# A change to a kernel

A Trainium2 kernel in Tile for eight cores. Each change is traced through the code before it is run; then its result is given, and at the end why.

## The inputs

From the reference program:

~~~python
D_MODEL = 1024
BATCH = 1
SEQ = 512
DEPTH = 1
N_HEADS = 8
HEAD_DIM = 64
ATTN_WIDTH = N_HEADS * HEAD_DIM
MOBA_BLOCK = 256
MOBA_TOPK = 3
Q_CHUNK = 128
POOL_WINDOWS = (2, 4, 8, 16)
N_POOL_GROUPS = len(POOL_WINDOWS)
POOL_WIDTH = D_MODEL // 2
POOL_GROUP_IN = POOL_WIDTH // N_POOL_GROUPS
POOL_GROUP_OUT = D_MODEL // N_POOL_GROUPS
N_BRANCHES = 2
IN_PROJ_WIDTH = 3 * ATTN_WIDTH + POOL_WIDTH + N_BRANCHES * D_MODEL
N_EXPERT_GROUPS = 4
EXPERTS_PER_GROUP = 8
N_EXPERTS = N_EXPERT_GROUPS * EXPERTS_PER_GROUP
TOP_K_INNER = 2
EXPERT_HIDDEN = 256
N_ADA = 6
EPS = 1e-6
kernel_name = "hybrid_moba_pool_hiermoe_adaln"
_drawn_inputs = setup_float32
def setup_float32(seed: int = 0) -> dict:
    key = jax.random.key(0)
    ks = jax.random.split(key, 24)
    f32 = jnp.float32
    L, D = DEPTH, D_MODEL
    def nrm(k, shape, s):
        return jax.random.normal(k, shape, f32) * s
    return {
        "x": nrm(ks[0], (BATCH, SEQ, D), 1.0),
        "c": nrm(ks[1], (BATCH, D), 1.0),
        "w_ada": nrm(ks[2], (L, D, N_ADA * D), 0.5 * D ** -0.5),
        "b_ada": nrm(ks[3], (L, N_ADA * D), 0.01),
        "norm1": 1.0 + nrm(ks[4], (L, D), 0.05),
        "w_in": nrm(ks[5], (L, D, IN_PROJ_WIDTH), D ** -0.5),
        "q_norm": 1.0 + nrm(ks[6], (L, HEAD_DIM), 0.05),
        "k_norm": 1.0 + nrm(ks[7], (L, HEAD_DIM), 0.05),
        "w_attn_up": nrm(ks[8], (L, ATTN_WIDTH, D), ATTN_WIDTH ** -0.5),
        "w_pool": nrm(ks[9], (L, N_POOL_GROUPS, POOL_GROUP_IN, POOL_GROUP_OUT), POOL_GROUP_IN ** -0.5),
        "pool_scale": 1.0 + nrm(ks[10], (L, D), 0.1),
        "w_out": nrm(ks[11], (L, D, D), D ** -0.5),
        "norm2": 1.0 + nrm(ks[12], (L, D), 0.05),
        "w_router_g": nrm(ks[13], (L, D, N_EXPERT_GROUPS), D ** -0.5),
        "b_router_g": nrm(ks[14], (L, N_EXPERT_GROUPS), 0.01),
        "w_router_e": nrm(ks[15], (L, D, N_EXPERTS), D ** -0.5),
        "b_router_e": nrm(ks[16], (L, N_EXPERTS), 0.01),
        "w1": nrm(ks[17], (L, N_EXPERT_GROUPS, EXPERTS_PER_GROUP, D, EXPERT_HIDDEN), D ** -0.5),
        "w3": nrm(ks[18], (L, N_EXPERT_GROUPS, EXPERTS_PER_GROUP, D, EXPERT_HIDDEN), D ** -0.5),
        "w2": nrm(ks[19], (L, N_EXPERT_GROUPS, EXPERTS_PER_GROUP, EXPERT_HIDDEN, D), EXPERT_HIDDEN ** -0.5),
    }
def setup_float32(seed=0):
    import zlib
    import numpy as np
    out = dict(_drawn_inputs(seed))
    spreads = {}
    factors = {'b_ada': 4.5,
     'norm1': 5.324,
     'q_norm': 8.0,
     'k_norm': 8.0,
     'pool_scale': 3.319,
     'norm2': 3.939,
     'b_router_g': 8.0,
     'b_router_e': 8.0}
    for name, (base, spread) in spreads.items():
        noise = np.random.default_rng([zlib.crc32(name.encode()), seed]).standard_normal(out[name].shape)
        drawn = base * np.exp(spread * noise) if base else spread * noise
        out[name] = __import__('jax').numpy.asarray(drawn.astype(out[name].dtype))
    for name, factor in factors.items():
        out[name] = (out[name] * factor).astype(out[name].dtype)
    return out
def setup_inputs():
    return {k: jnp.asarray(v).astype(jnp.bfloat16) for k, v in setup_float32(0).items()}
~~~

## The kernel

This version passes the check below. Lines that stand in the diff are not repeated here, as marked.

~~~python
import numpy as np
import ml_dtypes
from concourse import mybir
import concourse.bass as bass
F = mybir.dt.float32
BF = mybir.dt.bfloat16
FR = mybir.dt.float32r
H = mybir.dt.float16
U32 = mybir.dt.uint32
ALU = mybir.AluOpType
ACT = mybir.ActivationFunctionType
AX = mybir.AxisListType
ALL = [list(range(8))]
EIGHT = ("core_a", "core_b", "hbm")
EPS = 1e-6
NEG = -1e30
def input_shard_spec():
    grp = ("core_a", "core_b")
    return {
        "w_ada": (None, EIGHT, None),
        "c": (None, EIGHT),
        "pool_scale": (None, EIGHT),
        "w_pool": (None, grp, None, "hbm"),
        "w1": (None, grp, "hbm", None, None),
        "w3": (None, grp, "hbm", None, None),
        "w2": (None, grp, "hbm", None, None),
    }
def _consts():
    p = np.arange(128)
    cb = np.zeros((128, 768), np.float32)
    cb[:, 0:128] = np.eye(128)
    cb[:, 128:256] = np.where(p[None, :] > p[:, None], NEG, 0.0)
    cb[:, 256:384] = np.where(p[:, None] > p[None, :], NEG, 0.0)
    cb[:, 384:512] = (p[:, None] % 64) < (p[None, :] % 64)
    cb[:, 512:576] = np.arange(64)[None, :] + 1
    cb[:, 640:768] = 1.0
    cf = np.zeros((128, 512 + 32 + 8), np.float32)
    cf[:, 0:512] = np.arange(512)[None, :]
    cf[:, 512:544] = np.arange(32)[None, :]
    cf[:, 544:552] = 64 * np.arange(8)[None, :] + (p[:, None] % 64)
    tab = np.zeros((8, 24), np.float32)
    for i in range(8):
        g = i // 2
        w = 2 ** (g + 1)
        tab[i, 0:4] = [1.0 if j <= g else 0.0 for j in range(4)]
        tab[i, 4] = 1.0 / w
        tab[i, 8:24] = 1.0 / np.minimum(np.arange(16) + 1, w)
    return cb.astype(ml_dtypes.bfloat16), cf, tab
def kernel(tc, ins, outs):
    nc = tc.nc
    V, S, G, T, SY = nc.vector, nc.scalar, nc.gpsimd, nc.tensor, nc.sync
    out = outs[0]
    cbn, cfn, tabn = _consts()
# ... lines 54 to 161 stand in the diff
                T.matmul(ps[:, j, :], wada[:, (c0 + j) * 128:(c0 + j + 1) * 128], chl[:], start=True, stop=True)
            part = st([128, n], F, "part" + nm)
            V.tensor_reduce(part[:], ps[:], axis=AX.X, op=ALU.add)
            every = st([128, 8, n], F, "evm" + nm)
            with tc.collective(replica_groups=ALL, shared_outs=[every[:]], sems=1) as cc:
# ... lines 167 to 178 stand in the diff
            for k2 in range(2):
# ... lines 180 to 202 stand in the diff
                T.matmul(ps[:], win[:, k, o:o + 128], hh[:, k, :], start=(k == 0), stop=False)
# ... lines 204 to 228 stand in the diff
                T.matmul(vz[:, i, :], hh[:, k, i * 128:(i + 1) * 128], win[:, k, 128:192], start=(k == 0), stop=False)
# ... lines 230 to 275 stand in the diff
        G.memset(sbt[:, 0:16], 0.0)
        src = p32
        for j, dst in enumerate((sa, sbt, sa, sbt)):
            sh = 1 << j
            V.scalar_tensor_tensor(dst[:, 16:528], src[:, 16 - sh:528 - sh], tab[:, j:j + 1], src[:, 16:528],
                                   op0=ALU.mult, op1=ALU.add)
            src = dst
        pl = et([128, 512], F, "pl")
        V.scalar_tensor_tensor(pl[:, 16:512], src[:, 32:528], tab[:, 4:5], p32[:, 32:528], op0=ALU.mult, op1=ALU.subtract)
        V.tensor_tensor(pl[:, 0:16], src[:, 16:32], tab[:, 8:24], op=ALU.mult)
        V.tensor_tensor(pl[:, 0:16], pl[:, 0:16], p32[:, 16:32], op=ALU.subtract)
        plh = et([128, 512], BF, "plh")
        pll = et([128, 512], BF, "pll")
        S.copy(plh[:], pl[:])
        V.tensor_tensor(pll[:], pl[:], plh[:], op=ALU.subtract)
# ... lines 291 to 417 stand in the diff
        ei = st([128, 8], U32, "ei")
        V.max_index(out=ei[:], in_max=e8[:], in_values=elf)
        eif = st([128, 2], F, "eif")
        V.tensor_copy(eif[:], ei[:, 0:2])
        eneg = st([128, 1], F, "eneg")
        V.tensor_scalar(eneg[:], e8[:, 0:1], -1.0, None, op0=ALU.mult)
        ex = st([128, 1], F, "ex")
        S.activation(ex[:], e8[:, 1:2], ACT.Exp, bias=eneg[:, 0:1])
        w12 = st([128, 2], F, "w12")
        V.scalar_tensor_tensor(w12[:, 0:1], ex[:], 1.0, gsum[:], op0=ALU.add, op1=ALU.mult)
        V.reciprocal(w12[:, 0:1], w12[:, 0:1])
        V.tensor_tensor(w12[:, 1:2], w12[:, 0:1], ex[:], op=ALU.mult)
        cm = st([128, 32], F, "cm")
        cm2 = st([128, 32], F, "cm2")
        V.tensor_scalar(cm[:], iota32, eif[:, 0:1], w12[:, 0:1], op0=ALU.is_equal, op1=ALU.mult)
        V.tensor_scalar(cm2[:], iota32, eif[:, 1:2], w12[:, 1:2], op0=ALU.is_equal, op1=ALU.mult)
        V.tensor_tensor(cm[:], cm[:], cm2[:], op=ALU.add)
        cg = st([128, 8, 4], F, "cg")
        with tc.collective(replica_groups=ALL, shared_outs=[cg[:]], sems=1) as cc:
            (recv,) = cc.sems
            inc = cc.remote_dma_broadcast_einops(cg[:], cm[:], remote_sem=recv, rearrange="R p (S e) -> S p R e")
            cc.wait_inc(recv, inc, acquire=[cg[:]])
        ind = st([128, 8, 4], BF, "ind")
        V.tensor_scalar(ind[:], cg[:], 0.0, None, op0=ALU.is_gt)
        posp = bank((128, 8, 4), F, "posp")
        T.matmul(posp[:], tri2[0:64, :], ind[0:64], start=True, stop=False)
        for r in range(7):
            T.matmul(posp[:, r + 1:8, :], onesb[0:64, :], ind[0:64, r:r + 1, :].to_broadcast([64, 7 - r, 4]),
                     start=False, stop=(r == 6))
        pos = st([128, 8, 4], BF, "pos")
        V.scalar_tensor_tensor(pos[:], posp[:], 1.0, ind[:], op0=ALU.add, op1=ALU.mult)
        val = st([128, 8, 5], H, "val")
        V.tensor_copy(val[:, :, 0:4], cg[:])
        V.tensor_copy(val[:, :, 4:5], tokid.unsqueeze(2))
        oh = lt([128, 8, 4, 64], BF, "oh")
        for r in range(8):
            V.tensor_tensor(oh[:, r], pos[:, r, :].unsqueeze(2).to_broadcast([128, 4, 64]),
                            iota1.unsqueeze(1).to_broadcast([128, 4, 64]), op=ALU.is_equal)
        gb = [bank((128, 2, 256), F, "gb") for _ in range(4)]
        for j in range(4):
            for r in range(8):
                for dh in range(2):
                    T.matmul(gb[dh * 2 + j // 2][:, j % 2, :], hg[dh * 64:dh * 64 + 64, r, j * 128:(j + 1) * 128],
                             oh[dh * 64:dh * 64 + 64, r].rearrange("p a b -> p (a b)"), start=(r == 0), stop=(r == 7))
        xg = lt([128, 8, 256], BF, "xg")
        for j in range(4):
            for dh in range(2):
                (S.copy if dh else V.tensor_copy)(xg[:, dh * 4 + j, :], gb[dh * 2 + j // 2][:, j % 2, :])
        slp = bank((128, 2, 5), F, "slp")
        for pr in range(2):
            for r in range(8):
                T.matmul(slp[:, pr, :], oh[0:64, r, 2 * pr:2 * pr + 2, :].rearrange("p a b -> p (a b)"), val[0:64, r, :],
                         start=(r == 0), stop=(r == 7))
        sl = st([128, 2, 2], F, "sl")
        for pr in range(2):
            V.tensor_copy(sl[:, pr, 0:1], slp[:, pr, 4:5])
            for q in range(2):
                V.tensor_scalar(sl[q * 64:q * 64 + 64, pr, 1:2], slp[q * 64:q * 64 + 64, pr, 2 * pr + q:2 * pr + q + 1],
                                0.5, None, op0=ALU.mult)
        sm = lt([128, 2, 512], BF, "sm")
        for pr in range(2):
            V.tensor_scalar(sm[:, pr, :], iota512, sl[:, pr, 0:1], sl[:, pr, 1:2], op0=ALU.is_equal, op1=ALU.mult)
        hid = lt([128, 4, 2, 64], BF, "hid")
        y = lt([128, 2, 2, 512], BF, "y")
        for e in range(4):
            ab = bank((128, 2, 2, 64), F, "ab")
# ... lines 484 to 490 stand in the diff
            V.scalar_tensor_tensor(tt[:], tt[:], 1.0, ab[:, 0], op0=ALU.add, op1=ALU.mult)
            V.tensor_tensor(hid[:, e], tt[:], ab[:, 1], op=ALU.mult)
        for pr in range(2):
            for hf in range(2):
                yp = bank(name="yp")
# ... lines 496 to 502 stand in the diff
        for s in range(8):
            op = bank(name="op")
            for pr in range(2):
                for dh in range(2):
                    T.matmul(op[dh * 64:dh * 64 + 64, :], sm[:, pr, s * 64:(s + 1) * 64], y[:, pr, dh, :],
                             start=(pr == 0), stop=(pr == 1))
            (S.copy if s % 2 else V.tensor_copy)(part[:, s, :], op[:])
        precv = lt([128, 8, 512], BF, "precv")
        with tc.collective(replica_groups=ALL, shared_outs=[precv[:]], sems=1) as cc:
            (recv,) = cc.sems
            inc = cc.remote_dma_broadcast_einops(precv[:], part[:], remote_sem=recv, rearrange="R p S f -> S p R f")
            cc.wait_inc(recv, inc, acquire=[precv[:]])
        fin = bank(name="fin")
        for j in range(4):
            for w in (x2h, x2l):
                for dh in range(2):
                    T.matmul(fin[dh * 64:dh * 64 + 64, j * 128:(j + 1) * 128], w[:, dh * 4 + j, :], ident,
                             start=(j == 0 and w is x2h), stop=False, skip_group_check=True)
        for r in range(8):
            T.matmul(fin[:], ident, precv[:, r, :], start=False, stop=(r == 7), skip_group_check=True)
        o = st([128, 512], BF, "o")
        V.tensor_copy(o[:, 0:256], fin[:, 0:256])
        S.copy(o[:, 256:512], fin[:, 256:512])
        og = lt([128, 8, 512], BF, "og")
        with tc.collective(replica_groups=ALL, shared_outs=[og[:]], sems=1) as cc:
            (recv,) = cc.sems
            inc = cc.remote_dma_broadcast_einops(og[:], o[:], remote_sem=recv, repeat="R p f -> S p R f")
            cc.wait_inc(recv, inc, acquire=[og[:]])
        ov = out[0, :, :].rearrange("(r t) (h f) -> h t r f", r=8, h=2)
        SY.dma_start(out=ov[0], in_=og[0:64])
        S.dma_start(out=ov[1], in_=og[64:128])
        la.__exit__(None, None, None)
~~~

## The check

Each version is built for the chip and then run in the instruction-level simulator with its race detector on. The run must end, and the outputs must be finite and agree with the reference within bounds. A version can fail by a data race, a semaphore race, a deadlock, NaN or inf, wrong values, a read of memory that it has not written, or a refusal by the build. The simulator fills memory that was never written with NaN and refuses most reads of bytes that still belong to an earlier tile. Tile gives a tile its slot at its first write; tiles of one tag take their slots in the order in which the code first writes them, while other ready work may be reordered; a deadlock over slots is found when the kernel is built. The race detector takes semaphore waits and drains, with what follows from them, as order. Queue order serves between TensorE's matmuls and transposes, except in the row-tile case below; on another engine it does not order a compute instruction's write after an earlier compute instruction's read, whatever the distance. It also counts as data races, when nothing orders them, two engines on one PSUM bank and 32-partition quadrant, reads included; two matmuls from different row tiles of one tiling mode into one bank and quadrant; and two Pool instructions in which different Q7 cores both read or both write the same 16 partitions, the cores being counted from each operand's start partition. A wait on an engine's compute instruction covers its earlier compute instructions. Most reads of SBUF or PSUM bytes last written under another tensor's name are refused, padding included.

## Change 1, to the kernel above

~~~diff
--- before.py
+++ after.py
@@ -54,108 +54,107 @@
     cb_d = nc.inline_tensor(cbn, name="kc_cb")
     cf_d = nc.inline_tensor(cfn, name="kc_cf")
     tab_d = nc.inline_tensor(tabn, name="kc_tab")
-    pid = SY.partition_id()
     with tc.sbuf_pool(name="sb", bufs=1) as sb, tc.psum_pool(name="ps", bufs=8) as pp:
-        def st(shape, dt, name):
-            return sb.tile(shape, dt, name=name)
+        def st(shape, dt, name, **kw):
+            return sb.tile(shape, dt, name=name, **kw)
         ea = tc.sbuf_pool(name="ea", bufs=1)
         eap = ea.__enter__()
         def et(shape, dt, name, **kw):
             return eap.tile(shape, dt, name=name, **kw)
         def bank(shape=(128, 512), dt=F, name="bank"):
             return pp.tile(list(shape), dt, name=name, tag="b")
+        ROW = [128, 8, 64]
+        wada = et([128, 6144], BF, "wada")
+        SY.dma_start(out=wada[:, 0:2048], in_=ins["w_ada"][0, :, 0:2048])
+        xt = et([128, 4, 1024], BF, "xt")
+        for i in range(4):
+            S.dma_start(out=xt[:, i, :], in_=ins["x"][0, i * 128:(i + 1) * 128, :])
         vecs = et([128, 128], BF, "vecs")
         V.memset(vecs[:], 0.0)
         SY.dma_start(out=vecs[72:73, :], in_=ins["c"][:, :])
-        SY.dma_start(out=vecs[73:74, :], in_=ins["pool_scale"][:, :])
-        SY.dma_start(out=vecs[0:48, :], in_=ins["b_ada"][0, :].rearrange("(a b) -> a b", b=128))
-        SY.dma_start(out=vecs[48:56, :], in_=ins["norm1"][0, :].rearrange("(a b) -> a b", b=128))
-        SY.dma_start(out=vecs[56:64, :], in_=ins["norm2"][0, :].rearrange("(a b) -> a b", b=128))
-        SY.dma_start(out=vecs[64:65, 0:64], in_=ins["q_norm"][:, :])
-        SY.dma_start(out=vecs[64:65, 64:128], in_=ins["k_norm"][:, :])
         cb = st([128, 768], BF, "cb")
-        S.dma_start(out=cb[:], in_=cb_d[:, :])
+        G.dma_start(out=cb[:], in_=cb_d[:, :])
+        G.dma_start(out=vecs[0:48, :], in_=ins["b_ada"][0, :].rearrange("(a b) -> a b", b=128))
+        G.dma_start(out=vecs[48:56, :], in_=ins["norm1"][0, :].rearrange("(a b) -> a b", b=128))
+        G.dma_start(out=vecs[56:64, :], in_=ins["norm2"][0, :].rearrange("(a b) -> a b", b=128))
+        G.dma_start(out=vecs[73:74, :], in_=ins["pool_scale"][:, :])
+        G.dma_start(out=vecs[64:65, 0:64], in_=ins["q_norm"][:, :])
+        G.dma_start(out=vecs[64:65, 64:128], in_=ins["k_norm"][:, :])
         ident = cb[:, 0:128]
         maskS = cb[:, 128:256]
         maskT = cb[:, 256:384]
         tri2 = cb[:, 384:512]
         iota1 = cb[:, 512:576]
         onesb = cb[:, 640:768]
-        wada = et([128, 6144], BF, "wada")
-        SY.dma_start(out=wada[:, 0:2048], in_=ins["w_ada"][0, :, 0:2048])
-        xt = et([128, 4, 1024], BF, "xt")
-        for i in range(4):
-            S.dma_start(out=xt[:, i, :], in_=ins["x"][0, i * 128:(i + 1) * 128, :])
+        pid = SY.partition_id()
+        p2 = pid >> 1
         xo = et([64, 1024], BF, "xo")
         win = et([128, 8, 576], BF, "win")
         wi = ins["w_in"]
-        p2 = pid >> 1
         for off, idx, n, o in (
-            (0, pid, 64, 0), (512, pid, 64, 64), (1536, p2, 128, 192), (1024, pid, 64, 128),
+            (0, pid, 64, 0), (512, pid, 64, 64), (1024, pid, 64, 128), (1536, p2, 128, 192),
             (2048, pid, 128, 320), (3072, pid, 128, 448),
         ):
             SY.dma_start(out=win[:, :, o:o + n],
                          in_=wi[0, :, bass.ds(idx * n + off, n)].rearrange("(k p) n -> p k n", p=128))
-        SY.dma_start(out=xo[:], in_=ins["x"][0, bass.ds(pid * 64, 64), :])
         tab = st([128, 24], F, "tab")
         SY.dma_start(out=tab[:], in_=tab_d[bass.ds(pid, 1), :].broadcast_to([128, 24]))
+        wpl = st([128, 128], BF, "wpl")
+        SY.dma_start(out=wpl[:], in_=ins["w_pool"][0, 0, :, :])
+        SY.dma_start(out=xo[:], in_=ins["x"][0, bass.ds(pid * 64, 64), :])
+        SY.dma_start(out=wada[:, 2048:4096], in_=ins["w_ada"][0, :, 2048:4096])
+        SY.dma_start(out=wada[:, 4096:6144], in_=ins["w_ada"][0, :, 4096:6144])
+        wup = st([128, 8, 1024], BF, "wup")
+        upv = ins["w_attn_up"][0, :, :].rearrange("(h d) n -> d h n", d=64)
+        for i in range(2):
+            SY.dma_start(out=wup[0:64, 4 * i:4 * i + 4, :], in_=upv[:, 4 * i:4 * i + 4, :])
+        wr = st([128, 8, 40], BF, "wr")
+        G.memset(wr[:], 0.0)
+        SY.dma_start(out=wr[:, :, 0:4], in_=ins["w_router_g"][0, :, :].rearrange("(k p) n -> p k n", p=128))
+        SY.dma_start(out=wr[:, :, 8:40], in_=ins["w_router_e"][0, :, :].rearrange("(k p) n -> p k n", p=128))
+        br = st([1, 40], BF, "br")
+        G.memset(br[:], -3e38)
+        SY.dma_start(out=br[:, 0:4], in_=ins["b_router_g"][:, :])
+        SY.dma_start(out=br[:, 8:40], in_=ins["b_router_e"][:, :])
         cf = st([128, 552], F, "cf")
-        S.dma_start(out=cf[:], in_=cf_d[:, :])
+        SY.dma_start(out=cf[:], in_=cf_d[:, :])
         iota512 = cf[:, 0:512]
         iota32 = cf[:, 512:544]
         iota4 = cf[:, 512:516]
         tokid = cf[:, 544:552]
-        SY.dma_start(out=wada[:, 2048:4096], in_=ins["w_ada"][0, :, 2048:4096])
-        SY.dma_start(out=wada[:, 4096:6144], in_=ins["w_ada"][0, :, 4096:6144])
-        wpl = st([128, 128], BF, "wpl")
-        SY.dma_start(out=wpl[:], in_=ins["w_pool"][0, 0, :, :])
-        wup = st([128, 8, 1024], BF, "wup")
-        upv = ins["w_attn_up"][0, :, :].rearrange("(h d) n -> d h n", d=64)
-        SY.dma_start(out=wup[0:64, :, :], in_=upv)
-        SY.dma_start(out=wup[64:128, :, :], in_=upv)
         wout = st([128, 8, 1024], BF, "wout")
         wov = ins["w_out"][0, :, :].rearrange("(k p) n -> p k n", p=128)
         for i in range(4):
             SY.dma_start(out=wout[:, 2 * i:2 * i + 2, :], in_=wov[:, 2 * i:2 * i + 2, :])
-        wr = st([128, 8, 36], BF, "wr")
-        SY.dma_start(out=wr[:, :, 0:4], in_=ins["w_router_g"][0, :, :].rearrange("(k p) n -> p k n", p=128))
-        SY.dma_start(out=wr[:, :, 4:36], in_=ins["w_router_e"][0, :, :].rearrange("(k p) n -> p k n", p=128))
-        br = st([1, 36], BF, "br")
-        SY.dma_start(out=br[:, 0:4], in_=ins["b_router_g"][:, :])
-        SY.dma_start(out=br[:, 4:36], in_=ins["b_router_e"][:, :])
         epsc = st([128, 1], F, "epsc")
         G.memset(epsc[:], EPS)
-        onesD = st([128, 128], FR, "onesD")
+        onesf = st([128, 128], F, "onesf")
+        G.memset(onesf[:], 1.0)
+        hb = st([128, 128], F, "hb")
+        G.memset(hb[:], 0.0)
+        G.memset(hb[0:64, 0:64], 1.0 / 64)
+        G.memset(hb[64:128, 64:128], 1.0 / 64)
         onesH = st([128, 128], FR, "onesH")
         ones1 = st([128, 128], FR, "ones1")
-        cst = st([128, 3, 128], F, "cst")
-        G.memset(cst[:, 0, :], 1.0 / 1024)
-        G.memset(cst[:, 1, :], 0.0)
-        G.memset(cst[0:64, 1, 0:64], 1.0 / 64)
-        G.memset(cst[64:128, 1, 64:128], 1.0 / 64)
-        G.memset(cst[:, 2, :], 1.0)
-        G.tensor_copy(onesD[:], cst[:, 0, :])
-        G.tensor_copy(onesH[:], cst[:, 1, :])
-        G.tensor_copy(ones1[:], cst[:, 2, :])
+        G.tensor_copy(onesH[:], hb[:])
+        G.tensor_copy(ones1[:], onesf[:])
         vps = bank((128, 128), BF, "vps")
         T.transpose(vps[:], vecs[:], ident)
         vt = st([128, 80], F, "vt")
         V.tensor_copy(vt[:], vps[:, 0:80])
         badaT, n1T, n2T = vt[:, 0:48], vt[:, 48:56], vt[:, 56:64]
         ccol, pscol = vt[:, 72:73], vt[:, 73:74]
-        gain = st([128, 1], F, "gain")
-        V.tensor_scalar(gain[0:64, :], vt[0:64, 64:65], 0.125, None, op0=ALU.mult)
-        V.tensor_copy(gain[64:128, :], vt[64:128, 64:65])
         th = st([128, 1], F, "th")
-        S.activation(th[:], ccol, ACT.Tanh, scale=0.5)
+        S.activation(th[:], ccol, ACT.Exp, scale=-1.0)
+        V.tensor_scalar(th[:], th[:], 1.0, None, op0=ALU.add)
+        V.reciprocal(th[:], th[:])
         ca = st([128, 1], F, "ca")
-        V.tensor_scalar(th[:], th[:], 1.0, 0.5, op0=ALU.add, op1=ALU.mult)
         V.tensor_tensor(ca[:], th[:], ccol, op=ALU.mult)
         chl = st([128, 2], BF, "chl")
         V.tensor_copy(chl[:, 0:1], ca[:])
         V.tensor_tensor(chl[:, 1:2], ca[:], chl[:, 0:1], op=ALU.subtract)
         mod = st([128, 48], F, "mod")
-        def ada(c0, c1, nm):
+        def ada_send(c0, c1, nm):
             n = c1 - c0
             ps = bank((128, n, 2), F, "adaps")
             for j in range(n):
@@ -167,12 +166,22 @@
                 (recv,) = cc.sems
                 inc = cc.remote_dma_broadcast_einops(every[:], part[:], remote_sem=recv, repeat="R p f -> S p R f")
                 cc.wait_inc(recv, inc, acquire=[every[:]])
+            return every
+        def ada_recv(every, c0, c1):
             V.tensor_reduce(mod[:, c0:c1], every[:].rearrange("p r f -> p f r"), axis=AX.X, op=ALU.add)
             V.tensor_tensor(mod[:, c0:c1], mod[:, c0:c1], badaT[:, c0:c1], op=ALU.add)
-        ada(0, 16, "a")
-        A1 = st([128, 8], F, "A1")
-        V.scalar_tensor_tensor(A1[:], mod[:, 8:16], 1.0, n1T, op0=ALU.add, op1=ALU.mult)
-        msx = bank(name="msx")
+        eva = ada_send(0, 16, "a")
+        gain = st([128, 1], F, "gain")
+        V.tensor_scalar(gain[0:64, :], vt[0:64, 64:65], 0.125, None, op0=ALU.mult)
+        V.tensor_copy(gain[64:128, :], vt[64:128, 64:65])
+        ssq = st([128, 4], F, "ssq")
+        for i in range(4):
+            junk = et([128, 1024], BF, "junk", bufs=2)
+            if i % 2:
+                S.activation(junk[:], xt[:, i, :], ACT.Square, accum_out=ssq[:, i:i + 1])
+            else:
+                V.scalar_tensor_tensor(junk[:], xt[:, i, :], 1.0, xt[:, i, :], op0=ALU.mult, op1=ALU.mult,
+                                       accum_out=ssq[:, i:i + 1])
         xps = []
         for kk in range(4):
             xp = bank((128, 2, 512), BF, "xp")
@@ -180,23 +189,38 @@
                 for i in range(4):
                     T.transpose(xp[:, k2, i * 128:(i + 1) * 128],
                                 xt[:, i, (2 * kk + k2) * 128:(2 * kk + k2 + 1) * 128], ident)
-            sq = et([128, 2, 512], FR, "sq", bufs=2)
-            S.activation(sq[:], xp[:], ACT.Square)
-            for k2 in range(2):
-                T.matmul(msx[:], onesD[:], sq[:, k2, :], start=(kk == 0 and k2 == 0), stop=(kk == 3 and k2 == 1))
             xps.append(xp)
-        rsx = et([128, 512], F, "rsx")
-        S.activation(rsx[:], msx[:], ACT.Sqrt, bias=epsc[:, 0:1])
-        V.reciprocal(rsx[:], rsx[:])
-        u = et([128, 8, 512], F, "u")
-        for k in range(8):
-            V.tensor_tensor(u[:, k, :], xps[k // 2][:, k % 2, :], rsx[:], op=ALU.mult)
+        ada_recv(eva, 0, 16)
+        A1 = st([128, 8], F, "A1")
+        V.scalar_tensor_tensor(A1[:], mod[:, 8:16], 1.0, n1T, op0=ALU.add, op1=ALU.mult)
         hh = et([128, 8, 512], BF, "hh")
         hl = et([128, 8, 512], BF, "hl")
         for k in range(8):
-            S.activation(hh[:, k, :], u[:, k, :], ACT.Identity, scale=A1[:, k:k + 1], bias=mod[:, k:k + 1])
-            G.tensor_scalar(u[:, k, :], u[:, k, :], A1[:, k:k + 1], mod[:, k:k + 1], op0=ALU.mult, op1=ALU.add)
-            V.tensor_tensor(hl[:, k, :], u[:, k, :], hh[:, k, :], op=ALU.subtract)
+            xk = xps[k // 2][:, k % 2, :]
+            S.activation(hh[:, k, :], xk, ACT.Copy, scale=A1[:, k:k + 1])
+            V.scalar_tensor_tensor(hl[:, k, :], xk, A1[:, k:k + 1], hh[:, k, :], op0=ALU.mult, op1=ALU.subtract)
+        B1 = st([128, 8, 2], BF, "B1")
+        V.tensor_copy(B1[:, :, 0:1], mod[:, 0:8].unsqueeze(2))
+        V.tensor_tensor(B1[:, :, 1:2], mod[:, 0:8].unsqueeze(2), B1[:, :, 0:1], op=ALU.subtract)
+        rc = st([128, 3, 4], F, "rc")
+        lnr = st([128, 4], F, "lnr")
+        S.activation(lnr[:], ssq[:], ACT.Ln, scale=1.0 / 1024, bias=epsc[:, 0:1])
+        S.activation(rc[:, 0, :], lnr[:], ACT.Exp, scale=-0.5)
+        S.activation(rc[:, 1, :], lnr[:], ACT.Exp, scale=0.5)
+        V.tensor_scalar(rc[:, 2, :], ssq[:], EPS / 1024, EPS * EPS, op0=ALU.mult, op1=ALU.add)
+        rsb = et([128, 512], F, "rsb")
+        rib = et([128, 512], F, "rib")
+        deps = et([128, 4, 128], FR, "deps")
+        for i in range(4):
+            G.tensor_scalar(deps[:, i, :], ident, rc[:, 2, i:i + 1], 1.0, op0=ALU.mult, op1=ALU.mult)
+        for q, dst in ((1, rib), (0, rsb)):
+            dd = et([128, 4, 128], F, "dd", bufs=2)
+            for i in range(4):
+                G.tensor_scalar(dd[:, i, :], ident, rc[:, q, i:i + 1], 1.0, op0=ALU.mult, op1=ALU.mult)
+            bps = bank(name="bps")
+            for i in range(4):
+                T.matmul(bps[:, i * 128:(i + 1) * 128], onesf[:], dd[:, i, :], start=True, stop=True)
+            S.copy(dst[:], bps[:])
         def zcols(o, name):
             ps = bank(name=name)
             for k in range(8):
@@ -204,25 +228,37 @@
                 T.matmul(ps[:], win[:, k, o:o + 128], hl[:, k, :], start=False, stop=(k == 7))
             return ps
         qk = zcols(0, "qk")
+        zbp = bank((128, 4, 2), F, "zbp")
+        for g, (o, n) in enumerate(((0, 128), (128, 64), (320, 128), (448, 128))):
+            for k in range(8):
+                T.matmul(zbp[0:n, g, :], win[:, k, o:o + n], B1[:, k, :], start=(k == 0), stop=(k == 7))
+        zb = st([128, 4], F, "zb")
+        for g, n, sc in ((0, 128, 1.0), (1, 64, 1.0), (2, 128, 0.5), (3, 128, 0.5)):
+            V.tensor_reduce(zb[0:n, g:g + 1], zbp[0:n, g, :], axis=AX.X, op=ALU.add)
+        V.tensor_scalar(zb[:, 2:4], zb[:, 2:4], 0.5, None, op0=ALU.mult)
+        qf = et([128, 512], F, "qf")
         qsq = et([128, 512], FR, "qsq")
-        S.activation(qsq[:], qk[:], ACT.Square)
-        pz = zcols(192, "pz")
-        msq = bank(name="msq")
-        T.matmul(msq[:], onesH[:], qsq[:], start=True, stop=True)
         rq = et([128, 512], F, "rq")
-        S.activation(rq[:], msq[:], ACT.Sqrt, bias=epsc[:, 0:1])
-        V.reciprocal(rq[:], rq[:])
         qkn = et([128, 512], F, "qkn")
-        V.scalar_tensor_tensor(qkn[:], qk[:], gain[:, 0:1], rq[:], op0=ALU.mult, op1=ALU.mult)
         Lq = et([128, 512], BF, "Lq")
         K1 = et([128, 512], BF, "K1")
         K2 = et([128, 512], BF, "K2")
-        S.copy(Lq[0:64, :], qkn[0:64, :])
-        S.copy(K1[64:128, :], qkn[64:128, :])
-        S.copy(K1[0:64, :], qkn[64:128, :])
-        V.tensor_tensor(Lq[64:128, :], qkn[0:64, :], Lq[0:64, :], op=ALU.subtract)
-        V.tensor_tensor(K2[64:128, :], qkn[64:128, :], K1[64:128, :], op=ALU.subtract)
-        V.tensor_copy(K2[0:64, :], K2[64:128, :])
+        msq = [bank((128, 256), F, "msq") for _ in range(2)]
+        for a in range(2):
+            c = slice(256 * a, 256 * a + 256)
+            V.scalar_tensor_tensor(qf[:, c], rib[:, c], zb[:, 0:1], qk[:, c], op0=ALU.mult, op1=ALU.add)
+            S.activation(qsq[:, c], qf[:, c], ACT.Square)
+            T.matmul(msq[a][:], ones1[:], deps[:, 2 * a:2 * a + 2, :].rearrange("p a b -> p (a b)"), start=True, stop=False)
+            T.matmul(msq[a][:], onesH[:], qsq[:, c], start=False, stop=True)
+            S.activation(rq[:, c], msq[a][:], ACT.Ln)
+            S.activation(rq[:, c], rq[:, c], ACT.Exp, scale=-0.5)
+            V.scalar_tensor_tensor(qkn[:, c], qf[:, c], gain[:, 0:1], rq[:, c], op0=ALU.mult, op1=ALU.mult)
+            S.copy(Lq[0:64, c], qkn[0:64, c])
+            S.copy(K1[64:128, c], qkn[64:128, c])
+            G.tensor_copy(K1[0:64, c], qkn[64:128, c])
+            V.tensor_tensor(K2[64:128, c], qkn[64:128, c], K1[64:128, c], op=ALU.subtract)
+            V.tensor_tensor(Lq[64:128, c], qkn[0:64, c], Lq[0:64, c], op=ALU.subtract)
+            V.tensor_copy(K2[0:64, c], K2[64:128, c])
         vz = bank((128, 4, 64), F, "vz")
         for i in range(4):
             for k in range(8):
@@ -230,46 +266,68 @@
                 T.matmul(vz[:, i, :], hl[:, k, i * 128:(i + 1) * 128], win[:, k, 128:192], start=False, stop=(k == 7))
         vx = et([128, 4, 128], FR, "vx")
         for i in range(4):
-            V.tensor_copy(vx[:, i, 64:128], cst[:, 2, 0:64])
-        V.tensor_copy(vx[:, :, 0:64], vz[:])
+            G.tensor_copy(vx[:, i, 64:128], onesf[:, 0:64])
+            V.tensor_scalar(vx[:, i, 0:64], vz[:, i, :], rc[:, 0, i:i + 1], None, op0=ALU.mult)
+        mneg = st([128, 4], F, "mneg")
+        dg = et([128, 4, 128], BF, "dg")
+        pT = [et([128, 384], FR, "pT0"), et([128, 512], FR, "pT1"), et([128, 384], FR, "pT2")]
+        rden = et([64, 512], F, "rden")
+        a32 = et([64, 512], F, "a32")
+        at = et([128, 512], BF, "at")
+        def score(ps, c0, i):
+            n = 128 * (i + 1)
+            T.matmul(ps[:, c0:c0 + n], Lq[:, i * 128:n], K1[:, 0:n], start=True, stop=False)
+            T.matmul(ps[:, c0:c0 + n], Lq[:, i * 128:n], K2[:, 0:n], start=False, stop=False)
+            T.matmul(ps[:, c0 + i * 128:c0 + n], ident, maskS, start=False, stop=True)
+            V.reduce_max(mneg[:, i:i + 1], ps[:, c0:c0 + n], axis=AX.X)
+            V.tensor_scalar(dg[:, i, :], ident, mneg[:, i:i + 1], -1.0, op0=ALU.mult, op1=ALU.mult)
+        def scoreT(ps, c0, j, a):
+            lo, hi = max(128 * j, 256 * a), 256 * a + 256
+            n = hi - lo
+            T.matmul(ps[:, c0:c0 + n], K1[:, 128 * j:128 * j + 128], Lq[:, lo:hi], start=True, stop=False)
+            T.matmul(ps[:, c0:c0 + n], K2[:, 128 * j:128 * j + 128], Lq[:, lo:hi], start=False, stop=False)
+            if lo == 128 * j:
+                T.matmul(ps[:, c0:c0 + 128], ident, maskT, start=False, stop=False)
+            T.matmul(ps[:, c0:c0 + n], onesb, dg[:, lo // 128:hi // 128, :].rearrange("p a b -> p (a b)"),
+                     start=False, stop=True)
+        for a in range(2):
+            c = slice(256 * a, 256 * a + 256)
+            if a == 0:
+                sp = bank(name="sp")
+                score(sp, 0, 0)
+                score(sp, 128, 1)
+                groups = [(0, [(0, 0, 256), (1, 256, 128)])]
+            else:
+                for i in (2, 3):
+                    sp = bank(name="sp")
+                    score(sp, 0, i)
+                groups = [(1, [(0, 0, 256), (1, 256, 256)]), (2, [(2, 0, 256), (3, 256, 128)])]
+            av = bank((128, 256), F, "av")
+            for gi, js in groups:
+                sp = bank(name="sT")
+                for j, c0, n in js:
+                    scoreT(sp, c0, j, a)
+                w = sum(n for _, _, n in js)
+                S.activation(pT[gi][:, 0:w], sp[:, 0:w], ACT.Exp)
+                for j, c0, n in js:
+                    T.matmul(av[:, 256 - n:256], vx[:, j, :], pT[gi][:, c0:c0 + n], start=(j == 0), stop=(j == 2 * a + 1))
+            S.activation(rden[:, c], av[64:128, :], ACT.Ln)
+            S.activation(rden[:, c], rden[:, c], ACT.Exp, scale=-1.0)
+            V.tensor_tensor(a32[:, c], av[0:64, :], rden[:, c], op=ALU.mult)
+            S.activation(at[0:64, c], a32[:, c], ACT.Identity, bias=zb[0:64, 1:2])
+            V.scalar_tensor_tensor(at[64:128, c], a32[:, c], zb[0:64, 1:2], at[0:64, c], op0=ALU.add, op1=ALU.subtract)
+        pz = zcols(192, "pz")
         p32 = et([128, 528], F, "p32")
         G.memset(p32[:, 0:16], 0.0)
-        S.copy(p32[:, 16:528], pz[:])
-        mneg = st([128, 4], F, "mneg")
-        dg = et([128, 4, 128], BF, "dg")
-        for i in range(4):
-            n = 128 * (i + 1)
-            sp = bank(name="sp")
-            T.matmul(sp[:, 0:n], Lq[:, i * 128:n], K1[:, 0:n], start=True, stop=False)
-            T.matmul(sp[:, 0:n], Lq[:, i * 128:n], K2[:, 0:n], start=False, stop=False)
-            T.matmul(sp[:, i * 128:n], ident, maskS, start=False, stop=True)
-            V.reduce_max(mneg[:, i:i + 1], sp[:, 0:n], axis=AX.X)
-            V.tensor_scalar(dg[:, i, :], ident, mneg[:, i:i + 1], -1.0, op0=ALU.mult, op1=ALU.mult)
-        pT = et([128, 4, 512], FR, "pT")
-        for j in range(4):
-            lo = 128 * j
-            sp = bank(name="sT")
-            T.matmul(sp[:, lo:512], K1[:, lo:lo + 128], Lq[:, lo:512], start=True, stop=False)
-            T.matmul(sp[:, lo:512], K2[:, lo:lo + 128], Lq[:, lo:512], start=False, stop=False)
-            T.matmul(sp[:, lo:lo + 128], ident, maskT, start=False, stop=False)
-            T.matmul(sp[:, lo:512], onesb, dg[:, j:4, :].rearrange("p a b -> p (a b)"), start=False, stop=True)
-            S.activation(pT[:, j, lo:512], sp[:, lo:512], ACT.Exp)
-        av = bank(name="av")
-        for j in range(4):
-            T.matmul(av[:, 128 * j:512], vx[:, j, :], pT[:, j, 128 * j:512], start=(j == 0), stop=(j == 3))
-        rden = et([64, 512], F, "rden")
-        V.reciprocal(rden[:], av[64:128, :])
-        a32 = et([64, 512], F, "a32")
-        V.tensor_tensor(a32[:], av[0:64, :], rden[:], op=ALU.mult)
-        at = st([128, 512], BF, "at")
-        S.copy(at[0:64, :], a32[:])
-        V.tensor_tensor(at[64:128, :], a32[:], at[0:64, :], op=ALU.subtract)
+        V.tensor_tensor(p32[:, 16:528], pz[:], rsb[:], op=ALU.mult)
         gsend = st([128, 2, 512], F, "gsend")
         gaz = zcols(320, "gaz")
-        S.activation(gsend[:, 0, :], gaz[:], ACT.Tanh, scale=0.5)
+        V.tensor_tensor(gsend[:, 0, :], gaz[:], rsb[:], op=ALU.mult)
+        S.activation(gsend[:, 0, :], gsend[:, 0, :], ACT.Tanh, scale=0.5, bias=zb[:, 2:3])
         gpz = zcols(448, "gpz")
         sg = et([128, 512], F, "sg")
-        S.activation(sg[:], gpz[:], ACT.Tanh, scale=0.5)
+        V.tensor_tensor(sg[:], gpz[:], rsb[:], op=ALU.mult)
+        S.activation(sg[:], sg[:], ACT.Tanh, scale=0.5, bias=zb[:, 3:4])
         sa = et([128, 528], F, "sa")
         sbt = et([128, 528], F, "sbt")
         G.memset(sa[:, 0:16], 0.0)
@@ -291,127 +349,152 @@
         bp = bank(name="bp")
         T.matmul(bp[:], wpl[:], plh[:], start=True, stop=False)
         T.matmul(bp[:], wpl[:], pll[:], start=False, stop=True)
-        V.tensor_scalar(sg[:], sg[:], 1.0, pscol, op0=ALU.add, op1=ALU.mult)
+        G.tensor_scalar(sg[:], sg[:], 1.0, pscol, op0=ALU.add, op1=ALU.mult)
         V.tensor_tensor(gsend[:, 1, :], bp[:], sg[:], op=ALU.mult)
+        for i in range(8):
+            G.tensor_copy(wup[64:128, i, :], wup[0:64, i, :])
+        arecv = st([128, 8, 64], BF, "arecv")
         grecv = st([128, 8, 2, 64], F, "grecv")
-        with tc.collective(replica_groups=ALL, shared_outs=[grecv[:]], sems=1) as cc:
-            (recv,) = cc.sems
-            inc = cc.remote_dma_broadcast_einops(grecv[:], gsend[:], remote_sem=recv, rearrange="R p g (S t) -> S p R g t")
-            cc.wait_inc(recv, inc, acquire=[grecv[:]])
-        arecv = st([128, 8, 64], BF, "arecv")
-        with tc.collective(replica_groups=ALL, shared_outs=[arecv[:]], sems=1) as cc:
-            (recv,) = cc.sems
-            inc = cc.remote_dma_broadcast_einops(arecv[:], at[:], remote_sem=recv, rearrange="R p (S t) -> S p R t")
-            cc.wait_inc(recv, inc, acquire=[arecv[:]])
-        ada(16, 48, "b")
+        def a2a(dst, src, pattern):
+            with tc.collective(replica_groups=ALL, shared_outs=[dst[:]], sems=1) as cc:
+                (recv,) = cc.sems
+                inc = cc.remote_dma_broadcast_einops(dst[:], src[:], remote_sem=recv, rearrange=pattern)
+                cc.wait_inc(recv, inc, acquire=[dst[:]])
+        a2a(arecv, at, "R p (S t) -> S p R t")
+        a2a(grecv, gsend, "R p g (S t) -> S p R g t")
+        evb = ada_send(16, 48, "b")
+        ada_recv(evb, 16, 48)
         g1h = st([128, 8], F, "g1h")
         V.tensor_scalar(g1h[:], mod[:, 16:24], 0.5, None, op0=ALU.mult)
         A2 = st([128, 8], F, "A2")
         V.scalar_tensor_tensor(A2[:], mod[:, 32:40], 1.0, n2T, op0=ALU.add, op1=ALU.mult)
         B2 = mod[:, 24:32]
+        B2s = st([128, 8, 2], BF, "B2s")
+        V.tensor_copy(B2s[:, :, 0:1], B2.unsqueeze(2))
+        V.tensor_tensor(B2s[:, :, 1:2], B2.unsqueeze(2), B2s[:, :, 0:1], op=ALU.subtract)
         xops = bank((128, 8, 64), BF, "xops")
         for k in range(8):
             T.transpose(xops[:, k, :], xo[:, k * 128:(k + 1) * 128], ident[0:64, 0:64])
-        xoT = st([128, 8, 64], F, "xoT")
+        xoT = st(ROW, F, "xoT")
         V.tensor_copy(xoT[:], xops[:])
+        brp = bank((128, 40), F, "brp")
+        for k in range(8):
+            for q in range(2):
+                T.matmul(brp[:], B2s[:, k, q:q + 1].to_broadcast([128, 128]), wr[:, k, :], start=(k == 0 and q == 0), stop=False)
+        T.matmul(brp[:], onesb[0:1, :], br[:], start=False, stop=True)
+        brow = st([128, 40], F, "brow")
+        V.tensor_copy(brow[:], brp[:])
         g2r = st([128, 2, 512], F, "g2r")
+        b2r = st([128, 512], F, "b2r")
         for hf in range(2):
             gps = bank(name="gps")
             for c in range(4):
                 k = hf * 4 + c
-                dgt = sb.tile([128, 128], FR, name="dgt", bufs=2)
-                V.tensor_scalar(dgt[:], ident, mod[:, 40 + k:41 + k], None, op0=ALU.mult)
+                dgt = st([128, 128], FR, "dgt", bufs=3)
+                G.tensor_scalar(dgt[:], ident, mod[:, 40 + k:41 + k], 1.0, op0=ALU.mult, op1=ALU.mult)
                 T.matmul(gps[:, c * 128:(c + 1) * 128], ones1[:], dgt[:], start=True, stop=True)
             S.copy(g2r[:, hf, :], gps[:])
+        for hf in range(2):
+            gps = bank(name="gps2")
+            for c in range(4):
+                k = hf * 4 + c
+                dgt = st([128, 128], FR, "dgt", bufs=3)
+                G.tensor_scalar(dgt[:], ident, mod[:, 24 + k:25 + k], 1.0, op0=ALU.mult, op1=ALU.mult)
+                T.matmul(gps[:, c * 128:(c + 1) * 128], ones1[:], dgt[:], start=True, stop=True)
+            S.copy(b2r[hf * 64:hf * 64 + 64, :], gps[hf * 64:hf * 64 + 64, :])
         ea.__exit__(None, None, None)
         la = tc.sbuf_pool(name="la", bufs=1, reuse_waits="tile")
         lap = la.__enter__()
         def lt(shape, dt, name, **kw):
             return lap.tile(shape, dt, name=name, **kw)
-        w13 = lt([128, 4, 2, 8, 256], BF, "w13")
-        w2 = lt([128, 4, 2, 1024], BF, "w2")
-        for e in range(4):
-            SY.dma_start(out=w13[:, e, 0], in_=ins["w1"][0, 0, e].rearrange("(k p) n -> p k n", p=128))
-            SY.dma_start(out=w13[:, e, 1], in_=ins["w3"][0, 0, e].rearrange("(k p) n -> p k n", p=128))
-            SY.dma_start(out=w2[:, e], in_=ins["w2"][0, 0, e].rearrange("(k p) n -> p k n", p=128))
-        def bc(ap):
-            return ap.unsqueeze(2).to_broadcast([128, 8, 64])
-        bap = bank((128, 8, 64), F, "bap")
+        w13 = [lt([128, 2, 8, 256], BF, "w13_%d" % e) for e in range(4)]
+        w2 = [lt([128, 2, 1024], BF, "w2_%d" % e) for e in range(4)]
+        def load_expert(e):
+            return [
+                SY.dma_start(out=w13[e][:, 0], in_=ins["w1"][0, 0, e].rearrange("(k p) n -> p k n", p=128)),
+                SY.dma_start(out=w13[e][:, 1], in_=ins["w3"][0, 0, e].rearrange("(k p) n -> p k n", p=128)),
+                SY.dma_start(out=w2[e][:], in_=ins["w2"][0, 0, e].rearrange("(k p) n -> p k n", p=128)),
+            ]
+        loads = [load_expert(e) for e in range(4)]
+        bap = bank(ROW, F, "bap")
+        mg = st(ROW, F, "mg")
+        mh = st(ROW, BF, "mh")
+        ml = st(ROW, BF, "ml")
+        mo = bank(ROW, F, "mo")
+        x2 = st(ROW, F, "x2")
+        xa = st(ROW, F, "xa")
+        x2h = st(ROW, BF, "x2h")
+        x2l = st(ROW, BF, "x2l")
+        sq2 = st(ROW, FR, "sq2")
+        h2h = st(ROW, BF, "h2h")
+        h2l = st(ROW, BF, "h2l")
+        for m in range(4):
+            c = slice(2 * m, 2 * m + 2)
+            for n in (2 * m, 2 * m + 1):
+                for r in range(8):
+                    T.matmul(bap[:, n, :], wup[:, r, n * 128:(n + 1) * 128], arecv[:, r, :], start=(r == 0), stop=(r == 7))
+            V.scalar_tensor_tensor(mg[:, c], grecv[:, c, 0, :], 1.0, bap[:, c], op0=ALU.add, op1=ALU.mult)
+            V.tensor_tensor(mg[:, c], mg[:, c], grecv[:, c, 1, :], op=ALU.add)
+            S.copy(mh[:, c], mg[:, c])
+            V.tensor_tensor(ml[:, c], mg[:, c], mh[:, c], op=ALU.subtract)
+        for m in range(4):
+            for n in range(8):
+                for k in (2 * m, 2 * m + 1):
+                    for w in (mh, ml):
+                        T.matmul(mo[:, n, :], wout[:, k, n * 128:(n + 1) * 128], w[:, k, :],
+                                 start=(n == 0 and k == 0 and w is mh), stop=(k == 7 and w is ml), skip_group_check=True)
+        ms2 = bank((128, 2), F, "ms2")
+        lp = bank((128, 40), F, "lp")
         for n in range(8):
-            for r in range(8):
-                T.matmul(bap[:, n, :], wup[:, r, n * 128:(n + 1) * 128], arecv[:, r, :], start=(r == 0), stop=(r == 7))
-        mg = st([128, 8, 64], F, "mg")
-        V.scalar_tensor_tensor(mg[:], grecv[:, :, 0, :], 1.0, bap[:], op0=ALU.add, op1=ALU.mult)
-        V.tensor_tensor(mg[:], mg[:], grecv[:, :, 1, :], op=ALU.add)
-        mh = st([128, 8, 64], BF, "mh")
-        ml = st([128, 8, 64], BF, "ml")
-        S.copy(mh[:], mg[:])
-        V.tensor_tensor(ml[:], mg[:], mh[:], op=ALU.subtract)
-        mo = bank((128, 8, 64), F, "mo")
-        for n in range(8):
-            for k in range(8):
-                T.matmul(mo[:, n, :], wout[:, k, n * 128:(n + 1) * 128], mh[:, k, :], start=(k == 0), stop=False)
-                T.matmul(mo[:, n, :], wout[:, k, n * 128:(n + 1) * 128], ml[:, k, :], start=False, stop=(k == 7))
-        x2 = st([128, 8, 64], F, "x2")
-        V.tensor_tensor(x2[:], mo[:], bc(g1h[:]), op=ALU.mult)
-        V.tensor_tensor(x2[:], x2[:], xoT[:], op=ALU.add)
-        x2h = st([128, 8, 64], BF, "x2h")
-        x2l = st([128, 8, 64], BF, "x2l")
-        sq2 = st([128, 8, 64], FR, "sq2")
-        S.activation(sq2[:], x2[:], ACT.Square)
-        ms2 = bank((128, 64), F, "ms2")
+            V.scalar_tensor_tensor(x2[:, n, :], mo[:, n, :], g1h[:, n:n + 1], xoT[:, n, :], op0=ALU.mult, op1=ALU.add)
+        def dup(ap):
+            return ap.unsqueeze(1).to_broadcast([128, 2, 64])
+        for m in range(4):
+            c = slice(2 * m, 2 * m + 2)
+            S.activation(sq2[:, c], x2[:, c], ACT.Square)
+            G.tensor_tensor(xa[:, c], x2[:, c], A2[:, c].unsqueeze(2).to_broadcast([128, 2, 64]), op=ALU.mult)
+            S.copy(h2h[:, c], xa[:, c])
+            V.tensor_tensor(h2l[:, c], xa[:, c], h2h[:, c], op=ALU.subtract)
         for k in range(8):
-            T.matmul(ms2[:], onesD[:], sq2[:, k, :], start=(k == 0), stop=(k == 7))
-        xa = st([128, 8, 64], F, "xa")
-        V.tensor_tensor(xa[:], x2[:], bc(A2[:]), op=ALU.mult)
-        rs2 = st([128, 64], F, "rs2")
-        S.activation(rs2[:], ms2[:], ACT.Sqrt, bias=epsc[:, 0:1])
-        V.reciprocal(rs2[:], rs2[:])
-        V.tensor_tensor(xa[:], xa[:], rs2[:].unsqueeze(1).to_broadcast([128, 8, 64]), op=ALU.mult)
-        V.tensor_tensor(xa[:], xa[:], bc(B2), op=ALU.add)
-        h2h = st([128, 8, 2, 64], BF, "h2h")
-        h2l = st([128, 8, 2, 64], BF, "h2l")
-        for d in range(2):
-            S.copy(h2h[:, :, d, :], xa[:])
-        V.tensor_tensor(h2l[:, :, 0, :], xa[:], h2h[:, :, 0, :], op=ALU.subtract)
-        V.tensor_copy(h2l[:, :, 1, :], h2l[:, :, 0, :])
+            T.matmul(ms2[:], dup(sq2[:, k, :]), ones1[:, 0:2], start=(k == 0), stop=(k == 7))
+        rs2 = st([128, 1], F, "rs2")
+        S.activation(rs2[:], ms2[:, 0:1], ACT.Ln, scale=1.0 / 1024, bias=epsc[:, 0:1])
+        S.activation(rs2[:], rs2[:], ACT.Exp, scale=-0.5)
         S.copy(x2h[:], x2[:])
-        V.tensor_tensor(x2l[:], x2[:], x2h[:], op=ALU.subtract)
+        G.tensor_tensor(x2l[:], x2[:], x2h[:], op=ALU.subtract)
         htp = bank((128, 512), BF, "htp")
         for j in range(4):
             for dh in range(2):
-                T.transpose(htp[dh * 64:dh * 64 + 64, j * 128:(j + 1) * 128], h2h[:, dh * 4 + j, 0, :], ident)
+                T.transpose(htp[dh * 64:dh * 64 + 64, j * 128:(j + 1) * 128], h2h[:, dh * 4 + j, :], ident)
         ht = st([128, 512], BF, "ht")
-        S.copy(ht[:], htp[:])
+        V.scalar_tensor_tensor(ht[:], htp[:], rs2[:, 0:1], b2r[:], op0=ALU.mult, op1=ALU.add)
         hg = lt([128, 8, 512], BF, "hg")
         with tc.collective(replica_groups=ALL, shared_outs=[hg[:]], sems=1) as cc:
             (recv,) = cc.sems
             inc = cc.remote_dma_broadcast_einops(hg[:], ht[:], remote_sem=recv, repeat="R p f -> S p R f")
             cc.wait_inc(recv, inc, acquire=[hg[:]])
-        lp = bank((128, 36), F, "lp")
         for k in range(8):
-            T.matmul(lp[:], h2h[:, k].rearrange("p a b -> p (a b)"), wr[:, k, :], start=(k == 0), stop=False)
-            T.matmul(lp[:], h2l[:, k].rearrange("p a b -> p (a b)"), wr[:, k, :], start=False, stop=False)
-        T.matmul(lp[:], onesb[0:1, :], br[:], start=False, stop=True)
-        gl = st([128, 8], F, "gl")
-        G.memset(gl[:], -3e38)
-        V.tensor_copy(gl[:, 0:4], lp[:, 0:4])
+            for w in (h2h, h2l):
+                T.matmul(lp[:], dup(w[:, k, :]), wr[:, k, :], start=(k == 0 and w is h2h), stop=(k == 7 and w is h2l))
+        lg = st([128, 40], F, "lg")
+        V.scalar_tensor_tensor(lg[:], lp[:], rs2[:, 0:1], brow[:], op0=ALU.mult, op1=ALU.add)
+        gl = lg[:, 0:8]
         g8 = st([128, 8], F, "g8")
-        V.max(out=g8[:], in_=gl[:])
+        V.max(out=g8[:], in_=gl)
         gi = st([128, 8], U32, "gi")
-        V.max_index(out=gi[:], in_max=g8[:], in_values=gl[:])
+        V.max_index(out=gi[:], in_max=g8[:], in_values=gl)
         gif = st([128, 1], F, "gif")
         V.tensor_copy(gif[:], gi[:, 0:1])
         gneg = st([128, 1], F, "gneg")
         V.tensor_scalar(gneg[:], g8[:, 0:1], -1.0, None, op0=ALU.mult)
         gex = st([128, 4], F, "gex")
         gsum = st([128, 1], F, "gsum")
-        S.activation(gex[:], gl[:, 0:4], ACT.Exp, bias=gneg[:, 0:1], accum_out=gsum[:])
+        S.activation(gex[:], lg[:, 0:4], ACT.Exp, bias=gneg[:, 0:1], accum_out=gsum[:])
         pen = st([128, 4], F, "pen")
         V.tensor_scalar(pen[:], iota4, gif[:, 0:1], 1.0, op0=ALU.is_equal, op1=ALU.subtract)
         el = st([128, 4, 8], F, "el")
         V.scalar_tensor_tensor(el[:], pen[:].unsqueeze(2).to_broadcast([128, 4, 8]), 1e30,
-                               lp[:, 4:36].rearrange("p (a b) -> p a b", a=4), op0=ALU.mult, op1=ALU.add)
+                               lg[:, 8:40].rearrange("p (a b) -> p a b", a=4), op0=ALU.mult, op1=ALU.add)
         e8 = st([128, 8], F, "e8")
         elf = el[:].rearrange("p a b -> p (a b)")
         V.max(out=e8[:], in_=elf)
@@ -484,7 +567,7 @@
             for m in range(2):
                 for fc in range(2):
                     for k in range(8):
-                        T.matmul(ab[:, m, fc, :], w13[:, e, m, k, fc * 128:(fc + 1) * 128], xg[:, k, e * 64:(e + 1) * 64],
+                        T.matmul(ab[:, m, fc, :], w13[e][:, m, k, fc * 128:(fc + 1) * 128], xg[:, k, e * 64:(e + 1) * 64],
                                  start=(k == 0), stop=(k == 7))
             tt = sb.tile([128, 2, 64], F, name="tt", bufs=2)
             S.activation(tt[:], ab[:, 0], ACT.Tanh, scale=0.5)
@@ -496,7 +579,7 @@
                 for fc in range(2):
                     for q in range(2):
                         e = 2 * pr + q
-                        T.matmul(yp[q * 64:q * 64 + 64, :], hid[:, e, fc, :], w2[:, e, fc, hf * 512:(hf + 1) * 512],
+                        T.matmul(yp[q * 64:q * 64 + 64, :], hid[:, e, fc, :], w2[e][:, fc, hf * 512:(hf + 1) * 512],
                                  start=(fc == 0), stop=(fc == 1))
                 V.tensor_tensor(y[:, pr, hf, :], yp[:], g2r[:, hf, :], op=ALU.mult)
         part = lt([128, 8, 512], BF, "part")
~~~

### Trace

1. The hunks in order.
   - Prologue: `st` takes keywords. DMAs move between SY, S and G. `pid` is taken later, `wr`/`br` go to 40 columns, `wup` is loaded once, `cst` becomes `onesf` and `hb`, and silu goes through Exp.
   - `ada` splits into `ada_send`/`ada_recv`; `ssq` uses accumulator outputs.
   - The first norm folds into `hh = A1*x`, `B1`, `rc`, `rsb`, `rib`, `deps` and `zb`.
   - Attention runs in two halves: `msq` pair, `pT` list, `score`, `scoreT`. `pz` moves behind it, and `at` moves to pool `ea`.
   - Pool fills `wup[64:128]`, and `a2a` sends `at` before `gsend`.
   - The tail adds `brp`, `b2r`, per-expert `w13`/`w2`, chunked `bap`/`mo`, `dup` operands and 40 logits in `lg`.

2. First writers in the prologue. `vecs` is memset whole, then rows 0:74 come by DMA on SY and G; rows 74:128 stay 0. `wr` is memset to 0, then columns 0:4 and 8:40 load, so 4:8 are zeros. `br` is memset to -3e38, which is finite in bf16 (maximum about 3.39e38). Does Pool race on `hb`? `G.memset(hb[:], 0.0)` has cores 4-7 write partitions 64-127, and `G.memset(hb[64:128, 64:128], ...)` has cores 0-3 write them. The two overlap in one tile, so Tile records a WAW dependency and issues its semaphore. Closed by that dependency.

3. Silu: `Exp(-c)`, +1, reciprocal, times `ccol` gives c·sigmoid(c). Correct.

4. `ssq`: S writes columns 1 and 3, V writes 0 and 2, each by `accum_out` in F with a bf16 `junk`. The S form matches the ACTIVATE accumulator. For `V.scalar_tensor_tensor(..., op1=ALU.mult, accum_out=...)` the Trainium skill does not say which reduction the builder gives; a sum is what the name and the S twin imply. This remains a small open risk.

5. First norm algebra. `hh`+`hl` hold A1·x, so `qk` = W·A·x. `lnr = Ln(ssq/1024+EPS)`, so `rc[:,0]` = rs, `rc[:,1]` = 1/rs and `rc[:,2]` = EPS·ssq/1024 + EPS² = EPS/rs². `qf = rib*zb + qk` = z/rs. `msq` = EPS/rs² + mean(qf²), so qf/sqrt(msq) = z/sqrt(mean z² + EPS). Exact. For v, `vx` is scaled by rs per token and `zb[0:64,1:2]` is added after the division; softmax weights sum to one, so this is exact. The gates use tanh(0.5·rs·psum + 0.5·b), and `zb[:, 2:4]` is halved. `pz` drops its bias: a constant cancels in window mean minus value, and `tab[:, 8:24]` divides the first 16 tokens by their true counts. Closed.

6. Unwritten parts of `zb`: for g=1, n=64, so `zb[64:128,1]` is never written. Its readers take `zb[0:64, 1:2]`, `zb[:, 0:1]`, `[:, 2:3]` and `[:, 3:4]`, all written. `zbp` is likewise read only at `[0:n, g, :]`. Each `zbp` group finishes k=7 before the next `start`, so clearing bits loses no open sum.

7. Shared bank at `hh`/`hl`: S and V both read `xps[k//2]`. V also needs `hh[:, k]`, and Tile serializes two engines on one bank. Both read a bf16 PSUM operand, which is legal; V has only that one PSUM input.

8. Attention loops.
   - a=0: `score(sp,0,0)` fills 0:128 and `score(sp,128,1)` fills 128:384, mask at 256:384. The second `start` clears bits after the first group has ended.
   - `scoreT`: j=0 takes queries 0:256 into 0:256; j=1 has lo=128, n=128, into 256:384. w=384 equals `pT0`.
   - a=1: j=0 and j=1 have lo=256 and no mask, w=512 = `pT1`; j=2 takes 0:256 with mask; j=3 has lo=384, n=128, w=384 = `pT2`.
   - `av[:, 256-n:256]` puts j=1 (a=0) and j=3 (a=1) at 128:256, with `start` at j=0 and `stop` at 1 or 3.
   - `dg` blocks 0,1 then 2,3 are written before use. Closed.

9. Pool crossing partitions: `G.tensor_copy(K1[0:64, c], qkn[64:128, c])` has cores 0-3 read 64-127 and write 0-63. No other Pool instruction reads `qkn` or writes `K1`. For `wup`, each of the eight copies uses cores 0-3 on its own slice i, and no other Pool instruction touches it. The SY loads precede by RAW, and the `bap` matmuls follow by RAW.

10. `at` in `ea`: is it released while its send still reads it? `la` uses `reuse_waits="tile"`, and a tile's release depends on all accessors, the send among them. `la` tiles over those bytes therefore wait. That closes it as far as Tile's stated rule goes.

11. PSUM slots, tag "b", eight: vps, adaps, four xp, two bps, qk, zbp, two msq, vz, then sp, sT, av. The xp tiles free after `hl`, which needs only `eva`; bps frees after `S.copy`. qk takes the slot of vps or a later free one, zbp another. `av` and `lp` are created early but first written after `sT` and `htp`. From `mo` to `lp` at most mo, ms2, htp, lp and little else live together. Likely no cycle.

12. Space grows moderately: roughly 80 KiB for `sb` plus about 98 KiB for the larger of `ea`/`la`, far below 208 KiB.

13. `mo`: `start=(n == 0 and k == 0 and w is mh)` is the first matmul into the bank and clears all its bits in four quadrants. Other columns find the bit clear and overwrite once, then add, through m=3 with k=6,7. The Trainium skill's PSUM page gives exactly this: first_mm only on the first matmul there, with groups on disjoint columns. `bap` columns 2m,2m+1 are read by V between matmuls; Tile orders the bank, and completed data survive later `start`s.

14. Router. `brp[m,n]` sums B2 hi and lo times `wr`, plus `br`; columns 4:8 are -3e38. `lg = lp*rs2 + brow` stays finite, and 8 values feed `V.max`. `dup` makes stationary 2×64 columns, so `ms2` and `lp` repeat tokens on partitions 0-63 and 64-127, and `rs2` matches. Is a `[128,2,64]` stationary with a zero step legal? The operand has dim 0 as partitions and later element steps along the row, as the SBUF page requires; 128 columns give 128 output partitions. The builder's own shape check is not visible.

15. `ht = htp*rs2 + b2r`: partition dh*64+t, column j*128+f is feature dh*4+j. `b2r[hf*64:...]` holds blocks hf*4+c, the same mapping. The extra bf16 rounding before rs2 is of the size of the final rounding. `G.tensor_tensor` for `xa` and `x2l` uses only SBUF. `dgt` rotates three slots, each freed by its matmul.

16. Collectives: `arecv`, `grecv`, then `evmb`, in the same program order on all cores, each with its own `cc.sems`. No wait is removed.

17. Weighing: no fault follows from the printed lines. The riskiest new access is `at` sent from a pool that closes afterwards, closed by `la = tc.sbuf_pool(name="la", bufs=1, reuse_waits="tile")` with releases depending on every accessor. The residual risks are builder acceptance of the 3-D stationary and the meaning of V's `accum_out`. The forecast is a pass.

Verdict before the run: it passes the check (chance of passing: 77 in 100).

### Result

The version was refused by the build.

~~~text
AssertionError: matmul: the stationary operand (lhsT) lowers to [[512, 128], [0, 2], [1, 64]], which must be a [K, M] pattern with exactly one free dimension (got 3 dims including the partition dim); slice or rearrange lhsT so its free dims merge (the compiler back end: "RHS AP can only have one free dimension")
~~~

## Trying a fix

The message refuses a stationary operand that lowers to [[512, 128], [0, 2], [1, 64]]. Its row of 512 elements is the 8 x 64 of `ROW`, so it comes from `dup`: step 0 counted twice, then 64 elements at step 1. Steps 0 and 1 do not merge, which leaves two free dimensions where one is allowed. In code order `ms2` with `dup(sq2[:, k, :])` meets this first, and `lp` with `dup(w[:, k, :])` has the same slip. The `brp` broadcast has one free dimension and is sound. Step 14 raised the shape but left it open. A repair has to give `rs2` and the logits on all 128 partitions. For fp32r `sq2`, two stored copies avoid a new column position, since the Trainium skill's PSUM page says float32r matmuls force `col_grp` to 0xf. For bf16, `lp` can be written per half, as `op` and `fin` are.

~~~diff
--- before.py
+++ after.py
@@ -426,5 +426,5 @@
         x2h = st(ROW, BF, "x2h")
         x2l = st(ROW, BF, "x2l")
-        sq2 = st(ROW, FR, "sq2")
+        sq2 = st([128, 8, 2, 64], FR, "sq2")
         h2h = st(ROW, BF, "h2h")
         h2l = st(ROW, BF, "h2l")
@@ -448,14 +448,13 @@
         for n in range(8):
             V.scalar_tensor_tensor(x2[:, n, :], mo[:, n, :], g1h[:, n:n + 1], xoT[:, n, :], op0=ALU.mult, op1=ALU.add)
-        def dup(ap):
-            return ap.unsqueeze(1).to_broadcast([128, 2, 64])
         for m in range(4):
             c = slice(2 * m, 2 * m + 2)
-            S.activation(sq2[:, c], x2[:, c], ACT.Square)
+            for d in range(2):
+                S.activation(sq2[:, c, d, :], x2[:, c], ACT.Square)
             G.tensor_tensor(xa[:, c], x2[:, c], A2[:, c].unsqueeze(2).to_broadcast([128, 2, 64]), op=ALU.mult)
             S.copy(h2h[:, c], xa[:, c])
             V.tensor_tensor(h2l[:, c], xa[:, c], h2h[:, c], op=ALU.subtract)
         for k in range(8):
-            T.matmul(ms2[:], dup(sq2[:, k, :]), ones1[:, 0:2], start=(k == 0), stop=(k == 7))
+            T.matmul(ms2[:], sq2[:, k].rearrange("p a b -> p (a b)"), ones1[:, 0:2], start=(k == 0), stop=(k == 7))
         rs2 = st([128, 1], F, "rs2")
         S.activation(rs2[:], ms2[:, 0:1], ACT.Ln, scale=1.0 / 1024, bias=epsc[:, 0:1])
@@ -476,5 +475,7 @@
         for k in range(8):
             for w in (h2h, h2l):
-                T.matmul(lp[:], dup(w[:, k, :]), wr[:, k, :], start=(k == 0 and w is h2h), stop=(k == 7 and w is h2l))
+                for dh in range(2):
+                    T.matmul(lp[dh * 64:dh * 64 + 64, :], w[:, k, :], wr[:, k, :],
+                             start=(k == 0 and w is h2h), stop=(k == 7 and w is h2l))
         lg = st([128, 40], F, "lg")
         V.scalar_tensor_tensor(lg[:], lp[:], rs2[:, 0:1], brow[:], op0=ALU.mult, op1=ALU.add)
~~~

Each `sq2` block is now 128 adjacent columns, and `lp` takes 64 adjacent columns per half, so both stationaries have one free dimension. The `start` of each `lp` half clears bits in its own two quadrants only. `sq2` grows by 2 KiB per partition, well inside the space. The refusal stopped the build before simulation, so a fault in the remaining change, such as a race on `at`, V's `accum_out` or a routing near-tie, may still show. A pass is more likely than not. Chance of passing: 70 in 100.

The patched version passed the check.

The run confirms the shape fault and its cure in the check: every stationary operand built from `sq2`, `h2h` and `h2l` now has one free dimension. The patched version was not run on a chip. The patch adds no order beyond its own data. It gives up the single stored `sq2`, with a second `Square` per chunk, and splits each `lp` matmul into two halves; the single copies of `h2h` and `h2l` stay. None of the three risks named before the patched run (a race on `at`, V's `accum_out`, a routing near-tie) showed as a failure.

## Why change 1 failed

The rule is the builder's: the stationary operand of a matmul without `perf_mode=DoubleRow` is a [K, M] pattern with exactly one free dimension. Here the two free dimensions would merge only if the outer step equalled the inner count times the inner step, which is 64, and a broadcast gives 0. Before the change, `h2h = st([128, 8, 2, 64], BF, "h2h")` stored both copies and the `lp` matmul merged them with `rearrange("p a b -> p (a b)")`, while `ms2` took `sq2` as its moving operand.

On a chip. The build refuses this version, so no program exists and nothing reaches a chip.

The trace in hindsight. Step 14 went wrong. It asked whether "a `[128,2,64]` stationary with a zero step" is legal and answered from the rule on where an operand's partitions come from, which does not settle how many free dimensions a stationary operand may have. It counted 128 columns and stopped, then left the builder's shape check as unseen.

The printed code held the contrast: the kernel before the change merged its stored copies, and the other multi-dimensional stationary in the version is merged too, `oh[0:64, r, 2 * pr:2 * pr + 2, :].rearrange("p a b -> p (a b)")`. The other new broadcast stationary, `B2s[:, k, q:q + 1].to_broadcast([128, 128])`, has a single free dimension, and the patched version keeps it and passes. Step 17 listed the 3-D stationary as a residual risk but ranked the `at` release above it.

Step 11's "mo, ms2, htp, lp and little else" names no full slot sequence, so it did not show the absence of a cycle. Step 2 is false on `vecs`: the DMAs load rows 0:65, 72 and 73, so rows 65:72 also stay 0; nothing reads the columns of `vt` that they become, so this slip is harmless.

To carry over. When a change replaces a materialised copy by a broadcast view, write out the [step, count] list of each matmul's stationary operand and check that its free dimensions merge into one; a zero step over a longer inner run does not.
